# A change to a kernel

A Trainium2 kernel in Tile. Each change is traced through the code before it is run; then its result is given, and at the end why.

## The inputs

From the reference program:

~~~python
D_MODEL = 2048
BATCH = 1
SEQ = 256
DEPTH = 1
DEC_BATCH = 8
DEC_SEQ = 4
PAST_LEN = 2048
PAGE_SIZE = 128
N_META = 16
D_FF = 256 * ((8 * D_MODEL // 3 + 255) // 256)
W_POOL = D_MODEL // 2
W_SSM = D_MODEL // 2
POOL_WINDOWS = (2, 4, 8, 16)
N_POOL_GROUPS = len(POOL_WINDOWS)
POOL_GW = W_POOL // N_POOL_GROUPS
POOL_HIST = max(POOL_WINDOWS) - 1
SSM_GS = 16
N_SSM_GROUPS = W_SSM // SSM_GS
SSM_STATE = 64
W_IN = W_POOL + W_SSM + 2 * D_MODEL
RMS_EPS = 1e-6
kernel_name = "gated_pool_s5_macaron_decoder_step"
~~~

The reference program's inputs, by name, type and shape:

~~~text
x_prompt: float32 [1, 256, 2048]
x_sample: float32 [8, 4, 2048]
state_pool: float32 [1, 8, 15, 1024]
state_ssm_re: float32 [1, 8, 64, 64]
state_ssm_im: float32 [1, 8, 64, 64]
meta_tokens: float32 [16, 2048]
norm_ffn1: float32 [1, 2048]
ffn1_w_gate: float32 [1, 2048, 5632]
ffn1_w_up: float32 [1, 2048, 5632]
ffn1_w_down: float32 [1, 5632, 2048]
norm_mix: float32 [1, 2048]
w_in: float32 [1, 2048, 6144]
b_gate: float32 [1, 4096]
pool_w: float32 [1, 4, 256, 256]
pool_scale: float32 [1, 1024]
ssm_lambda_re: float32 [1, 64, 64]
ssm_lambda_im: float32 [1, 64, 64]
ssm_log_dt: float32 [1, 64]
ssm_b_re: float32 [1, 64, 64, 16]
ssm_b_im: float32 [1, 64, 64, 16]
ssm_c_re: float32 [1, 64, 16, 64]
ssm_c_im: float32 [1, 64, 16, 64]
ssm_d: float32 [1, 1024]
glu_w: float32 [1, 1024, 1024]
glu_b: float32 [1, 1024]
w_branch_a: float32 [1, 1024, 2048]
w_branch_b: float32 [1, 1024, 2048]
w_out: float32 [1, 2048, 2048]
norm_ffn2: float32 [1, 2048]
ffn2_w_gate: float32 [1, 2048, 5632]
ffn2_w_up: float32 [1, 2048, 5632]
ffn2_w_down: float32 [1, 5632, 2048]
final_norm: float32 [2048]
~~~

## The kernel

This version passes the check below. Parts that the changes do not touch are left out, as marked.

~~~python
import math
from contextlib import ExitStack
import concourse.bass as bass
import concourse.tile as tile
from concourse import mybir
from concourse.masks import make_identity
from concourse._compat import with_exitstack
F32 = mybir.dt.float32
F32R = mybir.dt.float32r
I32 = mybir.dt.int32
AF = mybir.ActivationFunctionType
ALU = mybir.AluOpType
PSUM = bass.MemoryType.PSUM
DRAM = bass.MemoryType.DRAM
P = 128
D = 2048
KD = D // P
DFF = 5632
NF = DFF // P
NMETA = 16
NPR = 256
NB = 8
NS = 4
NT = NMETA + NPR + NB * NS
NL = NT - NMETA
S0 = NMETA + NPR
EPS = 1e-6
FC = 4
KC = 4
AHEAD = 2
RAW = 4
SETRATE = 1.0
MIXRATE = 2.2
WP = 1024
KW = WP // P
HIST = 15
WINDOWS = (2, 4, 8, 16)
NJ = 32
JB = 2
NA = S0 // 16
NTV = 16 + NA
PAUSE = 2
BUFS = 6
KUFS = 6
MAGIC = 12582912.0
RSQRT_BITS = 1597463007.0 - 2147483648.0
TOK = [(0, 128), (128, 128), (256, 48)]
VROWS = {"norm_ffn1": (0, 16), "norm_mix": (16, 16), "norm_ffn2": (32, 16), "final_norm": (48, 16),
         "b_gate": (64, 32), "pool_scale": (96, 8), "ssm_d": (104, 8), "glu_b": (112, 8)}
def host_consts():
    import numpy as np
# ... lines 52 to 61 left out
    for b in range(NB):
        s[b, S0 + b * NS] = s[NB + b, S0 + b * NS] = 1.0
    return {"consts": c, "starts": s}
class Ctx:
    pass
def nm(g, s):
    g.uid += 1
    return f"{s}_{g.uid}"
def weight_order():
    def cols(name, c0, kd):
        return [(name, k0, KC, c0) for k0 in range(0, kd, KC)]
    def ffn_order(i):
        out = []
        down = lambda c: [(f"ffn{i}_w_down", c * FC, FC, q * 256) for q in range(8)]
        for p in range(NF // 2):
            out += cols(f"ffn{i}_w_gate", p * 256, KD) + cols(f"ffn{i}_w_up", p * 256, KD)
            if p >= 3 and p % 2 == 1:
                out += down((p - 3) // 2)
        return out + down(NF // FC - 1)
    out = ffn_order(1)
    for p in range(KW // 2):
        out += cols("w_in", WP + p * 256, KD)
    for p in range(KW // 2):
        out += cols("w_in", p * 256, KD)
    out += [("pool_w", 0, 4, 0), ("pool_w", 4, 4, 0)]
    for p in range(KD // 2):
        out += cols("w_in", 2 * WP + p * 256, KD) + cols("w_branch_a", p * 256, KW)
    for p in range(KD // 2):
        out += cols("w_in", 2 * WP + D + p * 256, KD)
    for p in range(KW // 2):
        out += cols("glu_w", p * 256, KW)
    for p in range(KD // 2):
        out += cols("w_branch_b", p * 256, KW)
    for p in range(KD // 2):
        out += cols("w_out", p * 256, KD)
    return out + ffn_order(2)
class Weights:
    def __init__(self, g, pool):
        self.g, self.pool = g, pool
        self.order = weight_order()
        self.raw, self.parts = {}, {}
        self.loaded = self.cut = self.used = 0
    def load(self):
        if self.loaded >= len(self.order):
            return
        g, i = self.g, self.loaded
        name, k0, kk, c0 = self.order[i]
        if name == "pool_w":
            src = g.I[name][0].rearrange("g (k p) c -> p (g k) c", p=P)[:, k0:k0 + kk]
        else:
            src = g.I[name][0][k0 * P:(k0 + kk) * P, c0:c0 + 256].rearrange("(k p) c -> p k c", p=P)
        self.raw[i] = self.pool.tile([P, KC, 256], F32, tag="raw", name=nm(g, "raw"), bufs=RAW)
        g.nc.sync.dma_start(self.raw[i], src)
        self.loaded += 1
    def split(self):
        if self.cut >= len(self.order):
            return
        g, nc, i = self.g, self.g.nc, self.cut
        raw = self.raw.pop(i)
        hi = self.pool.tile([P, KC, 256], F32R, tag="whi", name=nm(g, "whi"), bufs=AHEAD + 1)
        nc.scalar.copy(hi, raw)
        lo = self.pool.tile([P, KC, 256], F32R, tag="wlo", name=nm(g, "wlo"), bufs=AHEAD + 1)
        nc.vector.tensor_tensor(lo, raw, hi.bitcast(F32), ALU.subtract)
        self.parts[i] = hi, lo
        self.cut += 1
    def take(self, *key):
        i = self.used
        assert self.order[i] == key, (self.order[i], key)
        while self.cut < min(i + 1 + AHEAD, len(self.order)):
            if self.loaded <= self.cut:
                self.load()
            self.split()
        while self.loaded < min(self.cut + RAW, len(self.order)):
            self.load()
        self.used += 1
        return self.parts.pop(i)
def setup(ctx, tc, I):
    g = Ctx()
    nc = tc.nc
    g.tc, g.nc, g.I = tc, nc, I
    g.uid = 0
    g.side, g.rate, g.owed, g.post, g.paused = None, 0, 0.0, [], False
    g.dram = ctx.enter_context(tc.tile_pool(name="dram", bufs=1, space=DRAM))
    g.const = ctx.enter_context(tc.tile_pool(name="const", bufs=1))
    g.w = Weights(g, ctx.enter_context(tc.tile_pool(name="wpool", bufs=2)))
    g.act = ctx.enter_context(tc.tile_pool(name="act", bufs=1))
    g.parts = {"X": (g.act, 2 * KD)}
    g.psum = ctx.enter_context(tc.tile_pool(name="psum", bufs=5, space=PSUM))
    g.psaux = ctx.enter_context(tc.tile_pool(name="psaux", bufs=3, space=PSUM))
    g.ident = g.const.tile([P, P], F32, name="ident")
    make_identity(nc, g.ident)
    g.ones = g.const.tile([P, P], F32, name="ones")
    nc.vector.memset(g.ones, 1.0)
    g.vec = g.const.tile([P, 120], F32, name="vec")
    g.hc = g.const.tile([P, NT + NTV + 2], F32, name="hc")
    g.isc = g.dram.tile([32, JB, NT], F32R, name="isc")
    return g
def load_vectors(g, pool):
    nc, I = g.nc, g.I
    vr = pool.tile([P, P], F32, name="vr")
    for name, (r0, n) in VROWS.items():
        src = I[name] if name == "final_norm" else I[name][0]
        nc.scalar.dma_start(vr[r0:r0 + n], src.rearrange("(k p) -> k p", p=P))
    ps = bank(g, "vt", aux=True)
    nc.tensor.transpose(ps[:, :120], vr[:120], g.ident[:120, :120])
    nc.vector.tensor_copy(g.vec, ps[:, :120])
    nc.gpsimd.dma_start(g.hc, I["consts"])
def vcol(g, name, i):
    c = VROWS[name][0] + i
    return g.vec[:, c:c + 1]
def step(g):
    post, g.post = g.post, []
    for f in post:
        f()
    g.owed += g.rate
    while g.owed >= 1.0:
        g.owed -= 1.0
        got = next(g.side, None) if g.side is not None else None
        if got is None:
            g.side = None
        if got == PAUSE:
            g.rate, g.owed, g.paused = 0, 0.0, True
def flush(g):
    post, g.post = g.post, []
    for f in post:
        f()
def drain(g):
    while g.side is not None:
        if next(g.side, None) is None:
            g.side = None
def mm3(g, ps, wh, wl, x, start, stop):
    mm = g.nc.tensor.matmul
    mm(ps, wh, x[0], start=start, stop=False)
    mm(ps, wh, x[1], start=False, stop=False)
    mm(ps, wl, x[0], start=False, stop=stop)
def bank(g, name, aux=False):
    return (g.psaux if aux else g.psum).tile([P, 512], F32, tag="ps", name=nm(g, name))
def part(g, which, n):
    pool, bufs = g.parts[which]
    return pool.tile([P, NT], F32R, tag=which, name=nm(g, which), bufs=bufs)[:, :n]
def split(g, src, n, which, scale=None):
    nc = g.nc
    hi, lo = part(g, which, n), part(g, which, n)
    if scale is None:
        nc.scalar.copy(hi, src)
        nc.vector.tensor_tensor(lo, src, hi.bitcast(F32), ALU.subtract)
    else:
        nc.scalar.activation(hi, src, AF.Copy, scale=scale)
        nc.vector.scalar_tensor_tensor(lo, src, scale, hi.bitcast(F32), ALU.mult, ALU.subtract)
    return hi, lo
class Norm:
    def __init__(self, g, gain, n, which):
        self.g, self.gain, self.n, self.which = g, gain, n, which
        self.x = []
        self.acc = None
        self.r = None
    def add(self, m, xt, add=None):
        self.x.append(split(self.g, xt, self.n, self.which, vcol(self.g, self.gain, m)))
        self.square(m, xt, add)
    def square(self, m, xt, add=None):
        g, n, nc = self.g, self.n, self.g.nc
        if m == 0:
            self.acc = g.act.tile([P, NT], F32, tag="acc", name=nm(g, "acc"))[:, :n]
            nc.scalar.activation(self.acc, xt, AF.Square)
        else:
            sq = g.act.tile([P, NT], F32, tag="sq", name=nm(g, "sq"), bufs=2)[:, :n]
            nc.scalar.activation(sq, xt, AF.Square)
            (add or nc.vector.tensor_tensor)(self.acc, self.acc, sq, ALU.add)
    def toks(self):
        return [(0, P), (P, P), (self.n - P, P)]
    def inverse(self):
        g, nc = self.g, self.g.nc
        ps = bank(g, "ss", aux=True)
        for i, (t0, tn) in enumerate(self.toks()):
            nc.tensor.matmul(ps[:, 2 * i:2 * i + 2], self.acc[:, t0:t0 + tn], g.ones[:, :2], start=True, stop=True)
        y = g.act.tile([P, 3], F32, tag="rt", name=nm(g, "rt"))
        rsqrt(g, y, ps[:, 0:6:2], [P, 3])
        dg = g.act.tile([P, 3, P], F32, tag="dg", name=nm(g, "dg"))
        nc.vector.tensor_tensor(dg, g.ident.unsqueeze(1).to_broadcast([P, 3, P]),
                                y.unsqueeze(2).to_broadcast([P, 3, P]), ALU.mult)
        pr = bank(g, "rb", aux=True)
        for i, (t0, tn) in enumerate(self.toks()):
            nc.tensor.matmul(pr[:, t0:t0 + tn], g.ones, dg[:, i], start=True, stop=True)
        return pr[:, :self.n]
    def finish(self):
        self.r = self.g.act.tile([P, NT], F32, tag="rs_y", name=nm(self.g, "rs_y"), bufs=1)[:, :self.n]
        self.g.nc.vector.tensor_copy(self.r, self.inverse())
    def scaled(self, xts, pool):
        g, n, nc = self.g, self.n, self.g.nc
        pr = self.inverse()
        for m, xt in enumerate(xts):
            xn = pool.tile([P, NT], F32, tag="gs", name=nm(g, "xn"), bufs=2)[:, :n]
            nc.vector.scalar_tensor_tensor(xn, xt, vcol(g, self.gain, m), pr, ALU.mult, ALU.mult)
            self.x.append(split(g, xn, n, self.which))
def rsqrt(g, y, src, shape):
    V = g.nc.vector
    v, t = (g.act.tile(shape, F32, tag=f"rv{i}", name=nm(g, "rv")) for i in range(2))
    q = g.act.tile(shape, I32, tag="rq", name=nm(g, "rq"))
    V.tensor_scalar(v, src, 1.0 / D, EPS, ALU.mult, ALU.add)
    V.tensor_scalar(q, v.bitcast(I32), -0.5, RSQRT_BITS, ALU.mult, ALU.add)
    V.tensor_scalar(v, v, 0.5, None, ALU.mult)
    cur = q.bitcast(F32)
    for _ in range(3):
        V.tensor_tensor(t, cur, cur, ALU.mult)
        V.tensor_tensor(t, t, v, ALU.mult)
        V.scalar_tensor_tensor(y, t, 1.5, cur, ALU.subtract, ALU.mult)
        cur = y
def load_x(g, tp, norm):
    nc, I = g.nc, g.I
    xp = I["x_prompt"][0]
    xs = I["x_sample"].rearrange("b s d -> (b s) d")
    Q = KC * P
    tks = []
    def fetch(c):
        cs = slice(c * Q, (c + 1) * Q)
        tk = [tp.tile([P, Q], F32, tag=f"tok{i}", name=nm(g, "tok"), bufs=2) for i in range(3)]
        nc.sync.dma_start(tk[0][0:NMETA], I["meta_tokens"][:, cs])
        nc.sync.dma_start(tk[0][NMETA:P], xp[0:P - NMETA, cs])
        nc.sync.dma_start(tk[1], xp[P - NMETA:2 * P - NMETA, cs])
        nc.sync.dma_start(tk[2][0:NMETA], xp[2 * P - NMETA:NPR, cs])
        nc.sync.dma_start(tk[2][NMETA:48], xs[:, cs])
        tks.append(tk)
    def turn(c):
        for f in range(KC):
            m = c * KC + f
            ps = bank(g, "tx", aux=True)
            for i, (t0, tn) in enumerate(TOK):
                nc.tensor.transpose(ps[:, t0:t0 + tn], tks[c][i][:tn, f * P:(f + 1) * P], g.ident[:tn, :tn])
            norm.add(m, ps[:, :NT], nc.gpsimd.tensor_tensor)
            nc.vector.tensor_copy(g.x[m], ps[:, :NT])
    return fetch, turn
def proj(g, name, c0, xs, n, kd, before=None):
    ps = [bank(g, "pj")[:, :n] for _ in range(2)]
    for k0 in range(0, kd, KC):
        if before is not None:
            before(k0 // KC)
        wh, wl = g.w.take(name, k0, KC, c0)
        for kk in range(KC):
            k = k0 + kk
            for f in range(2):
                fs = slice(f * P, (f + 1) * P)
                mm3(g, ps[f], wh[:, kk, fs], wl[:, kk, fs], xs[k], k == 0, k == kd - 1)
        step(g)
    return ps
def ffn(g, pool, norm, i, hpart, done, before=None):
    nc, n = g.nc, norm.n
    h = []
    nchunk = NF // FC
    def gate_up(p):
        gs = []
        pg = proj(g, f"ffn{i}_w_gate", p * 256, norm.x, n, KD, before if p == 0 else None)
        def gated():
            if norm.r is None:
                norm.finish()
            for ps in pg:
                t = pool.tile([P, NT], F32, tag="gs", name=nm(g, "gs"), bufs=2)[:, :n]
                nc.vector.tensor_tensor(t, ps, norm.r, ALU.mult)
                nc.scalar.activation(t, t, AF.Silu)
                gs.append(t)
        g.post.append(gated)
        pu = proj(g, f"ffn{i}_w_up", p * 256, norm.x, n, KD)
        def upped():
            for f, ps in enumerate(pu):
                us = pool.tile([P, NT], F32, tag="us", name=nm(g, "us"), bufs=2)[:, :n]
                nc.vector.tensor_tensor(us, ps, norm.r, ALU.mult)
                nc.vector.tensor_tensor(us, us, gs[f], ALU.mult)
                h.append(split(g, us, n, hpart))
        g.post.append(upped)
    def added(m, ps):
        xm = g.x[m][:, NT - n:]
        nc.vector.scalar_tensor_tensor(xm, ps, 0.5, xm, ALU.mult, ALU.add)
    def down(c):
        for q in range(8):
            wh, wl = g.w.take(f"ffn{i}_w_down", c * FC, FC, q * 256)
            for dd in range(2):
                ds_ = slice(dd * P, (dd + 1) * P)
# ... lines 338 to 340 left out
                def out(m=q * 2 + dd, ps=ps):
                    added(m, ps)
                    if c == nchunk - 1:
                        done(m)
                if dd == 0:
                    first = out
            step(g)
            g.post += [first, out]
    for p in range(NF // 2):
        gate_up(p)
        if p >= 3 and p % 2 == 1:
            down((p - 3) // 2)
    down(nchunk - 1)
def dexp(g, pool, dst, src):
    nc = g.nc
    shape = [P, NJ]
    a, n, q, rd = (pool.tile(shape, F32, tag=f"ex{i}", name=nm(g, "ex")) for i in range(4))
    ni = pool.tile(shape, I32, tag="exi", name=nm(g, "exi"))
    nc.vector.tensor_scalar(a, src, -100.0, 89.0, ALU.max, ALU.min)
    nc.vector.tensor_scalar(n, a, 1.4426950408889634, MAGIC, ALU.mult, ALU.add)
    nc.vector.tensor_scalar(n, n, MAGIC, -127.0, ALU.subtract, ALU.max)
    nc.vector.scalar_tensor_tensor(rd, n, -0.693359375, a, ALU.mult, ALU.add)
    nc.vector.scalar_tensor_tensor(rd, n, 2.12194440e-4, rd, ALU.mult, ALU.add)
# ... lines 364 to 370 left out
def ssm_setup(g):
    nc, I, tc = g.nc, g.I, g.tc
    V = nc.vector
    tt, ts_, stt = V.tensor_tensor, V.tensor_scalar, V.scalar_tensor_tensor
    C = g.const
    g.rdec = C.tile([P, NJ], F32, name="rdec")
    g.clhs = [C.tile([P, NJ, 32], F32, name=f"clhs{i}") for i in range(3)]
    g.esc = [g.dram.tile([P, 3, JB, NT], F32, name=f"esc{b}") for b in range(NJ // JB)]
    g.bsc = [g.dram.tile([P, 3 * JB, P], F32R, name=f"bsc{b}") for b in range(NJ // JB)]
    tv = g.hc[:, NT:NT + NTV]
    with ExitStack() as cs_:
        sp = cs_.enter_context(tc.tile_pool(name="ssmset", bufs=1))
        T = lambda name, shape, **k: sp.tile(shape, F32, name=nm(g, name), tag=name, **k)
# ... lines 384 to 390 left out
        ps = bank(g, "pt", aux=True)
# ... lines 392 to 400 left out
        ts_(f, th, 1.0 / (2 * math.pi), MAGIC, ALU.mult, ALU.add)
        ts_(f, f, MAGIC, None, ALU.subtract)
        for c in (-6.28125, -1.934051513671875e-3, -1.2556659146019e-06):
            stt(th, f, c, th, ALU.mult, ALU.add)
        ts_(f, th, 1.0 / (2 * math.pi), None, ALU.mult)
        ts_(fh, f, 1.5 * 2.0 ** 11, 1.5 * 2.0 ** 11, ALU.add, ALU.subtract)
        tt(f, f, fh, ALU.subtract)
        lbr, lbi, cr, ci, dn, t0 = (T(f"l{i}", [P, NJ]) for i in range(6))
        nr = T("nr", [P, NJ])
        yield 1
        c1 = ExitStack()
        sp = c1.enter_context(tc.tile_pool(name="ssmtab", bufs=1))
        T = lambda name, shape, **k: sp.tile(shape, F32, name=nm(g, name), tag=name, **k)
        Tr, Ti = T("Tr", [P, NJ, NTV]), T("Ti", [P, NJ, NTV])
        HJ = NJ // 2
        for hf in range(2):
# ... lines 417 to 420 left out
            tt(u, fh[:, js].unsqueeze(2).to_broadcast(sh), tvb, ALU.mult)
            ts_(v, u, MAGIC, MAGIC, ALU.add, ALU.subtract)
            tt(u, u, v, ALU.subtract)
            tt(v, f[:, js].unsqueeze(2).to_broadcast(sh), tvb, ALU.mult)
            tt(u, u, v, ALU.add)
            yield 1
            ts_(n4, u, 4.0, MAGIC, ALU.mult, ALU.add)
            ts_(n4, n4, MAGIC, None, ALU.subtract)
            stt(u, n4, -0.25, u, ALU.mult, ALU.add)
            ts_(u, u, 2 * math.pi, None, ALU.mult)
# ... lines 431 to 442 left out
            a_, b_ = y2, v
            stt(b_, n4, -1.0, n4, ALU.mult, ALU.min)
            ts_(a_, b_, 1.0, None, ALU.add)
            stt(b_, b_, 2.0, n4, ALU.add, ALU.mult)
            tr, ti = Tr[:, js], Ti[:, js]
            tt(tr, c_, a_, ALU.mult)
            tt(n4, u, b_, ALU.mult)
            tt(tr, tr, n4, ALU.subtract)
            yield 1
            tt(ti, u, a_, ALU.mult)
# ... lines 453 to 456 left out
        for b in range(NJ // JB):
# ... lines 458 to 460 left out
            er, es, ed = ee[:, 0], ee[:, 1], ee[:, 2]
            for e, x0, y0, x1, y1, op in ((er, Tr, Tr, Ti, Ti, ALU.subtract), (e0, Tr, Ti, Ti, Tr, ALU.add)):
                for jj in range(JB):
                    j = b * JB + jj
                    lo3 = lambda t: t[:, j, 0:16].unsqueeze(1).to_broadcast(s3)
                    hi3 = lambda t: t[:, j, 16:NTV].unsqueeze(2).to_broadcast(s3)
                    f3 = lambda t: t[:, jj, :S0].rearrange("p (a b) -> p a b", b=16)
                    tt(f3(e), hi3(x0), lo3(y0), ALU.mult)
                    tt(f3(t2), hi3(x1), lo3(y1), ALU.mult)
                    yield 1
                tt(e[:, :, :S0], e[:, :, :S0], t2[:, :, :S0], op)
                yield 1
            tt(es[:, :, :S0], er[:, :, :S0], e0[:, :, :S0], ALU.add)
            yield 1
            tt(ed[:, :, :S0], er[:, :, :S0], e0[:, :, :S0], ALU.subtract)
            for k in range(3):
                for jj in range(JB):
                    nc.scalar.copy(ee[:, k, jj, S0:].rearrange("p (b s) -> p b s", s=NS),
                                   ee[:, k, jj, 0:NS].unsqueeze(1).to_broadcast([P, NB, NS]))
            nc.gpsimd.dma_start(g.esc[b], ee)
            yield 1
        tt(lbr, g.rdec, Tr[:, :, 1], ALU.mult)
        tt(lbi, g.rdec, Ti[:, :, 1], ALU.mult)
        tt(dn, lr, lr, ALU.mult)
        tt(t0, li, li, ALU.mult)
        tt(dn, dn, t0, ALU.add)
        V.reciprocal(dn, dn)
        ts_(nr, lbr, 1.0, None, ALU.subtract)
        tt(cr, nr, lr, ALU.mult)
        tt(t0, lbi, li, ALU.mult)
# ... lines 491 to 493 left out
        tt(t0, nr, li, ALU.mult)
        tt(ci, ci, t0, ALU.subtract)
        tt(ci, ci, dn, ALU.mult)
        c1.close()
        sp = cs_.enter_context(tc.tile_pool(name="ssmmat", bufs=1))
        T = lambda name, shape, **k: sp.tile(shape, F32, name=nm(g, name), tag=name, **k)
        h0 = [T(f"h0{i}", [P, NB, NJ]) for i in range(2)]
        for i, name in enumerate(("state_ssm_re", "state_ssm_im")):
            src = I[name][0].rearrange("b (j a) p -> (b j) (a p)", a=2)
            hrs = []
            for q in range(2):
                hr = T("hr", [P, P], bufs=4)
                nc.gpsimd.dma_start(hr, src[q * P:(q + 1) * P])
                hrs.append(hr)
            yield 1
            yield 1
            ps = bank(g, "h0", aux=True)
            for q, hr in enumerate(hrs):
                nc.tensor.transpose(ps[:, q * P:(q + 1) * P], hr, g.ident)
            V.tensor_copy(h0[i].rearrange("p b j -> p (b j)"), ps[:, :256])
# ... lines 514 to 517 left out
        tt(t8, h0[1], bc(lbi), ALU.mult)
        tt(ah[0], ah[0], t8, ALU.subtract)
        yield 1
        tt(ah[1], h0[1], bc(lbr), ALU.mult)
# ... lines 522 to 525 left out
        SB = [P, NJ, 16]
        bb = [T(f"bb{i}", SB) for i in range(2)]
        for i, name in enumerate(("ssm_b_re", "ssm_b_im")):
            nc.gpsimd.dma_start(bb[i], I[name][0].rearrange("(j a) p c -> (a p) j c", a=2))
        bc = lambda t: t.unsqueeze(2).to_broadcast(SB)
# ... lines 531 to 533 left out
        tt(m2, bb[1], bc(ci), ALU.mult)
        tt(bx[0], m1, m2, ALU.subtract)
        yield 1
        tt(m1, bb[0], bc(ci), ALU.mult)
# ... lines 538 to 542 left out
        cs = [T(f"cs{i}", [P, 8, 64]) for i in range(3)]
        for i, name in enumerate(("ssm_c_im", "ssm_c_re")):
            nc.gpsimd.dma_start(cs[2 - i], I[name][0].rearrange("(i g) c p -> (g c) i p", i=8))
        tt(cs[0], cs[1], cs[2], ALU.subtract)
        yield 1
        cx = [T(f"cx{i}", [P, 8, 2, 64]) for i in range(3)]
# ... lines 549 to 552 left out
        G = 4
        bds = {}
        def spread(h, i):
            if i == 0:
                bds[h] = T("bd", [P, G, 3, P], bufs=2)
                nc.gpsimd.memset(bds[h], 0.0)
            hj = slice(h * G, (h + 1) * G)
            bv = bds[h][:, :, i, :96].rearrange("p j (r a c) -> p j r a c", r=3, a=2)
            for a in range(2):
                for r in range(3):
                    nc.scalar.copy(bv[a * 64:(a + 1) * 64, :, r, a], bx[i][a * 64:(a + 1) * 64, hj])
            for r in range(2):
                nc.scalar.copy(bds[h][:, :, i, 96 + r * NB:96 + (r + 1) * NB], ah[i][:, :, hj].rearrange("p b j -> p j b"))
        def turned(h, q, jj, bl):
            ps = bank(g, "bt", aux=True)
            for i in range(3):
                nc.tensor.transpose(ps[:, i * P:(i + 1) * P], bds[h][:, q * JB + jj, i], g.ident)
            b3 = bl[:, jj * 3:jj * 3 + 3].rearrange("p i s -> p (i s)")
            nc.scalar.copy(b3, ps[:, :3 * P])
            tt(b3[64:96 + NB], ps[64:96 + NB, :3 * P], b3[64:96 + NB].bitcast(F32), ALU.subtract)
        for h in range(NJ // G + 1):
            if h < NJ // G:
# ... lines 575 to 577 left out
            if h >= 1:
                for q in range(G // JB):
                    bl = sp.tile([P, 3 * JB, P], F32R, name=nm(g, "bl"), tag="bl", bufs=2)
# ... lines 581 to 586 left out
        indr = sp.tile([32, JB, NT], F32R, name="indr")
# ... lines 588 to 599 left out
class Scan:
    def __init__(self, g, sp, usc, stk):
        self.g, self.sp, self.usc, self.up = g, sp, usc, stk
        self.st = g.mix.tile([P, 2, NB + 1, NJ], F32, name="states")
        self.stk = [sp.tile([P, JB, NT], F32R, name=f"stk{i}") for i in range(2)]
        for t in self.stk:
            g.nc.gpsimd.dma_start(t[96:], g.isc)
        self.sparts = []
        self.yps = {}
    def tile(self, name, bufs):
        return self.sp.tile([P, JB, NT], F32, tag=name, name=nm(self.g, name), bufs=bufs)
    def load(self, sb):
        g, sp, nc = self.g, self.sp, self.g.nc
        i, half = divmod(sb, 4 // JB)
        ee = sp.tile([P, 3, JB, NT], F32, tag="ee", name=nm(g, "ee"), bufs=2)
        bl = sp.tile([P, 3 * JB, P], F32R, tag="bl", name=nm(g, "bl"), bufs=1)
        nc.gpsimd.dma_start(self.stk[sb % 2][:96], self.up[i][half * JB:(half + 1) * JB].rearrange("j r t -> r j t"))
        nc.gpsimd.dma_start(bl, g.bsc[sb])
        nc.gpsimd.dma_start(ee, g.esc[sb])
        if half == 0:
            self.u = sp.tile([P, NL], F32, tag="u", name=nm(g, "u"), bufs=2)
            nc.gpsimd.dma_start(self.u, self.usc[i])
        return dict(ee=ee, bl=bl, bu={}, u=self.u)
    def into(self, sb, s, k):
        ri, jj = ((2, 0), (2, 1), (1, 0), (1, 1), (0, 0), (0, 1))[k]
        if jj == 0:
            s["bu"][ri] = self.tile("bu", BUFS)
        ps = bank(self.g, "bu", aux=True)[:, :NT]
        self.g.nc.tensor.matmul(ps, s["bl"][:, jj * 3 + ri], self.stk[sb % 2][:, jj], start=True, stop=True)
        self.g.nc.scalar.copy(s["bu"][ri][:, jj], ps)
    def outof(self, sb, s):
        g = self.g
        i, half = divmod(sb, 4 // JB)
        if half == 0:
            self.yps[i] = bank(g, "yps", aux=True)[:, :NL]
        for jj in range(JB):
            o = (half * JB + jj) * 32
            for k, h in enumerate((2, 1, 0)):
                g.nc.tensor.matmul(self.yps[i][o:o + 32], g.clhs[h][:, sb * JB + jj], s["k"][h][:, jj, NMETA:],
                                   start=k == 0, stop=k == 2)
    def act(self, i, u):
        g, nc = self.g, self.g.nc
        y = g.act.tile([P, NT], F32, tag="acc", name=nm(g, "gy"))[:, :NL]
        w = g.act.tile([P, NT], F32, tag="rs_y", name=nm(g, "gw"))[:, :NL]
# ... lines 644 to 647 left out
        nc.scalar.activation(w, w, AF.Sigmoid, scale=2.0 * 0.044715 * math.sqrt(2.0 / math.pi))
# ... lines 649 to 652 left out
    def rows(self, sb, s):
        g, nc = self.g, self.g.nc
        tt = nc.vector.tensor_tensor
        scan = lambda o, f, x: nc.vector.tensor_tensor_scan(fl(o), fl(f), fl(x), 0.0, ALU.mult, ALU.add)
        fl = lambda x: x.rearrange("p j t -> p (j t)")
        L = lambda x: x[:, :, NMETA:]
# ... lines 659 to 661 left out
        d0 = self.tile("d0", 1)
# ... lines 663 to 665 left out
        k1, k3, k2 = (self.tile("kk", KUFS) for _ in range(3))
# ... lines 667 to 669 left out
        def states():
            for ri, h in enumerate((k2, k3)):
                tt(self.st[:, ri, :, js].rearrange("p k j -> p j k"), k1[:, :, S0 - 1::NS], h[:, :, S0 - 1::NS],
                   ALU.subtract)
# ... lines 674 to 713 left out
    def store(self, O, sp):
        g, nc = self.g, self.g.nc
        for ri in range(2):
            src = self.st[:, ri].rearrange("p k j -> p (k j)")
            sm = O[6 + ri][0].rearrange("b (j a) p -> (b j) (a p)", a=2)
            pm = O[4 + ri][0, 0].rearrange("(j a) p -> j (a p)", a=2)
            for c0, cn, dst in ((0, NJ, pm), (NJ, P, sm[0:P]), (NJ + P, P, sm[P:2 * P])):
                ps = bank(g, "so", aux=True)
                nc.tensor.transpose(ps[:cn, :P], src[:, c0:c0 + cn], g.ident)
                so = sp.tile([P, P], F32, tag="so", name=nm(g, "so"), bufs=2)
                nc.scalar.copy(so[:cn], ps[:cn, :P])
                nc.gpsimd.dma_start(dst, so[:cn])
                yield 1
class Pool:
    def __init__(self, g, O):
        self.g, self.O = g, O
        pool, bufs = g.parts["Y"]
        T = lambda: pool.tile([P, NT], F32, tag="Y", name=nm(g, "pt"), bufs=bufs)
        self.u, self.d = T(), T()
        self.s = [T(), T()]
        LE = HIST + NS
        cut = lambda t, k: t[:, k * NB * LE:(k + 1) * NB * LE].rearrange("p (b t) -> p b t", t=LE)
        t1, t2 = T(), T()
        self.e, self.f = cut(t1, 0), [cut(t1, 1), cut(t2, 0)]
        self.LE = LE
        self.hist = {}
    def fetch(self, i):
        g = self.g
        h = g.mix.tile([NB * HIST, P], F32, tag="hist", name=nm(g, "hist"), bufs=2)
        g.nc.gpsimd.dma_start(h, g.I["state_pool"][0].rearrange("b t w -> (b t) w")[:, i * P:(i + 1) * P])
        self.hist[i] = h
    def tile(self, i, ps):
        g, nc, O = self.g, self.g.nc, self.O
        tt, stt = nc.vector.tensor_tensor, nc.vector.scalar_tensor_tensor
        w = WINDOWS[i // 2]
        u, d, LE = self.u, self.d[:, :NL], self.LE
        th = bank(g, "ph", aux=True)
        nc.tensor.transpose(th[:, :NB * HIST], self.hist.pop(i), g.ident[:NB * HIST, :NB * HIST])
        nc.scalar.copy(u, ps)
        e = self.e
        nc.scalar.copy(e[:, :, :HIST], th[:, :NB * HIST].rearrange("p (b t) -> p b t", t=HIST))
        nc.scalar.copy(e[:, :, HIST:], ps[:, S0:].rearrange("p (b s) -> p b s", s=NS))
        s, es, k, a = u, e, 1, 0
        while k < w:
            s2, e2 = self.s[a], self.f[a]
            tt(s2[:, 2 * k - 1:S0], s[:, 2 * k - 1:S0], s[:, k - 1:S0 - k], ALU.add)
            tt(e2[:, :, 2 * k - 1:], es[:, :, 2 * k - 1:], es[:, :, k - 1:LE - k], ALU.add)
            s, es, k, a = s2, e2, 2 * k, a ^ 1
        stt(d[:, :NPR], s[:, NMETA:S0], 1.0 / w, u[:, NMETA:S0], ALU.mult, ALU.subtract)
        stt(d[:, NPR:].rearrange("p (b s) -> p b s", s=NS), es[:, :, HIST:], 1.0 / w, e[:, :, HIST:],
            ALU.mult, ALU.subtract)
        tp = bank(g, "po", aux=True)
        nt = NT - (S0 - HIST)
        nc.tensor.transpose(tp[:nt, :P], u[:, S0 - HIST:], g.ident)
        up = g.mix.tile([nt, P], F32, tag="up", name=nm(g, "up"), bufs=2)
        nc.scalar.copy(up, tp[:nt, :P])
        cs = slice(i * P, (i + 1) * P)
        nc.gpsimd.dma_start(O[2][0, 0, :, cs], up[:HIST])
        nc.gpsimd.dma_start(O[3][0, :, HIST - NS:, cs], up[HIST:])
        return split(g, d, NL, "Y")
def mixer(g, norm, O):
    nc = g.nc
    live = [(a[:, NMETA:], b[:, NMETA:]) for a, b in norm.x]
    msc = [g.dram.tile([P, NL], F32, name=f"msc{m}") for m in range(KD)]
    gsc = [g.dram.tile([P, NL], F32, name=f"gsc{m}") for m in range(KD)]
    usc, stks, merged = [], [], []
    Z = lambda: g.act.tile([P, NT], F32, tag="sq", name=nm(g, "z"), bufs=2)[:, :NL]
    def u_in(i, ps):
        u = Z_(i)
        nc.scalar.copy(u, ps[:, NMETA:])
        hi = g.act.tile([P, NT], F32R, tag="acc", name=nm(g, "uh"))
        lo = g.act.tile([P, NT], F32R, tag="rs_y", name=nm(g, "ul"))
        nc.scalar.copy(hi, ps)
        nc.vector.tensor_tensor(lo, ps, hi.bitcast(F32), ALU.subtract)
        uk = g.dram.tile([P, NL], F32, name=nm(g, "usc"))
        nc.sync.dma_start(uk, u)
        stk = g.dram.tile([4, 96, NT], F32R, name=nm(g, "stk"))
        for k, x in enumerate((hi, lo, hi)):
            nc.gpsimd.dma_start(stk[:, k * 32:(k + 1) * 32], x)
        usc.append(uk)
        stks.append(stk)
    Z_ = lambda i: Z()
    def gate(ps, c):
        z = Z()
        nc.scalar.activation(z, ps, AF.Sigmoid, bias=vcol(g, "b_gate", c))
        return z
    with ExitStack() as cm:
        g.mix = cm.enter_context(g.tc.tile_pool(name="mix", bufs=1))
        with ExitStack() as cs:
            sp = cs.enter_context(g.tc.tile_pool(name="scan", bufs=1))
            scan = Scan(g, sp, usc, stks)
            pool = Pool(g, O)
            for p in range(KW // 2):
                ps = proj(g, "w_in", WP + p * 256, norm.x, NT, KD)
                g.post += [lambda i=2 * p + f, q=ps[f]: u_in(i, q) for f in range(2)]
                if p == 0:
                    g.side, g.rate = scan.run(), MIXRATE
                    g.owed = -2 * MIXRATE
            dparts, aparts = [], []
            for p in range(KW // 2):
                for f in range(2):
                    pool.fetch(2 * p + f)
                ps = proj(g, "w_in", p * 256, norm.x, NT, KD)
                g.post += [lambda i=2 * p + f, q=ps[f]: dparts.append(pool.tile(i, q)) for f in range(2)]
            flush(g)
            nc.gpsimd.dma_start(O[3][0, :, :HIST - NS], g.I["state_pool"][0, :, NS:])
            for q in range(4):
                if q % 2 == 0:
                    wh, wl = g.w.take("pool_w", 2 * q, 4, 0)
                for f in range(2):
                    ps = bank(g, "pw")[:, :NL]
                    for k in range(2):
                        fs = slice(f * P, (f + 1) * P)
                        kk = 2 * (q % 2) + k
                        mm3(g, ps, wh[:, kk, fs], wl[:, kk, fs], dparts[2 * q + k], k == 0, k == 1)
                    g.post.append(lambda i=2 * q + f, ps=ps: aparts.append(
                        split(g, ps, NL, "Y", vcol(g, "pool_scale", i))))
                    if f == 1:
                        step(g)
            for p in range(KD // 2):
                pg = proj(g, "w_in", 2 * WP + p * 256, live, NL, KD)
                z = []
                g.post.append(lambda: z.extend(gate(pg[f], 2 * p + f) for f in range(2)))
                pa = proj(g, "w_branch_a", p * 256, aparts, NL, KW)
                def gated(p=p, z=z, pa=pa):
                    for f in range(2):
                        nc.vector.tensor_tensor(z[f], pa[f], z[f], ALU.mult)
                        nc.sync.dma_start(msc[2 * p + f], z[f])
                g.post.append(gated)
            for p in range(KD // 2):
                pg = proj(g, "w_in", 2 * WP + D + p * 256, live, NL, KD)
                def gated(p=p, pg=pg):
                    for f in range(2):
                        nc.sync.dma_start(gsc[2 * p + f], gate(pg[f], KD + 2 * p + f))
                g.post.append(gated)
            flush(g)
            drain(g)
        g.side, g.rate = scan.store(O, g.mix), 0.5
        s2 = []
        for p in range(KW // 2):
            ps = proj(g, "glu_w", p * 256, scan.sparts, NL, KW)
            def glu(p=p, ps=ps):
                for f in range(2):
                    m = 2 * p + f
                    z, y = Z(), g.mix.tile([P, NL], F32, tag="ma", name=nm(g, "y"), bufs=3)
                    hi, lo = scan.sparts[m]
                    nc.scalar.activation(z, ps[f], AF.Sigmoid, bias=vcol(g, "glu_b", m))
                    nc.vector.tensor_tensor(y, hi.bitcast(F32), lo.bitcast(F32), ALU.add)
                    nc.vector.tensor_tensor(y, y, z, ALU.mult)
                    s2.append(split(g, y, NL, "Y"))
            g.post.append(glu)
        for p in range(KD // 2):
            T = lambda name: g.mix.tile([P, NL], F32, tag=name, name=nm(g, name), bufs=3)
            zm = []
            for f in range(2):
                z, ma = T("zb"), T("ma")
                nc.gpsimd.dma_start(z, gsc[2 * p + f])
                nc.gpsimd.dma_start(ma, msc[2 * p + f])
                zm.append((z, ma))
            ps = proj(g, "w_branch_b", p * 256, s2, NL, KW)
            def merge(ps=ps, zm=zm):
                for f, (z, ma) in enumerate(zm):
                    nc.vector.tensor_tensor(z, ps[f], z, ALU.mult)
                    nc.vector.tensor_tensor(z, z, ma, ALU.add)
                    merged.append(split(g, z, NL, "X"))
            g.post.append(merge)
        return merged, cm.pop_all()
def final(g, ctx, O):
    nc = g.nc
    yp = ctx.enter_context(g.tc.tile_pool(name="yout", bufs=1))
    toks = ((0, P), (P, P), (2 * P, NB * NS))
    ys = [yp.tile([tn, D], F32, name=f"y{i}") for i, (t0, tn) in enumerate(toks)]
    norm = Norm(g, "final_norm", NL, "Y")
    held = []
    def done(m):
        xm = g.x[m][:, NMETA:]
        norm.square(m, xm)
        xg = yp.tile([P, NL], F32, tag="xg", name=nm(g, "xg"), bufs=4)
        nc.scalar.activation(xg, xm, AF.Copy, scale=vcol(g, "final_norm", m))
        held.append(xg)
        if m % 4 == 3:
            four = list(held)
            held.clear()
            def turn():
                for i, (t0, tn) in enumerate(toks):
                    ps = bank(g, "ty", aux=True)
                    for q in range(4):
                        nc.tensor.transpose(ps[:tn, q * P:(q + 1) * P], four[q][:, t0:t0 + tn], g.ident)
                    eng = nc.scalar.copy if i == 0 else nc.vector.tensor_copy
                    eng(ys[i][:, (m - 3) * P:(m + 1) * P], ps[:tn])
            g.post.append(turn)
    def close():
        ss = yp.tile([P, 3], F32, name="ssq")
        nc.vector.memset(ss, 1.0)
        ps = bank(g, "ssq", aux=True)
        for i, (t0, tn) in enumerate(toks):
            nc.tensor.matmul(ps[:tn, 2 * i:2 * i + 2], norm.acc[:, t0:t0 + tn], g.ones[:, :2], start=True, stop=True)
            nc.vector.tensor_copy(ss[:tn, i:i + 1], ps[:tn, 2 * i:2 * i + 1])
        r = yp.tile([P, 3], F32, name="fr")
        rsqrt(g, r, ss, [P, 3])
        dst = (O[0][0, 0:P], O[0][0, P:2 * P], O[1].rearrange("b s d -> (b s) d"))
        for i, (t0, tn) in enumerate(toks):
            for q in range(2):
                y = ys[i][:, q * 1024:(q + 1) * 1024]
                if q == 0:
                    nc.vector.tensor_scalar(y, y, r[:tn, i:i + 1], None, ALU.mult)
                else:
                    nc.scalar.activation(y, y, AF.Copy, scale=r[:tn, i:i + 1])
                nc.sync.dma_start(dst[i][:, q * 1024:(q + 1) * 1024], y)
    return done, close
def body(ctx, tc, I, O):
    ctx.enter_context(tc.manual_schedule())
    g = setup(ctx, tc, I)
    nc = g.nc
    n1 = Norm(g, "norm_ffn1", NT, "X")
    n2 = Norm(g, "norm_mix", NT, "X")
    xsc = [g.dram.tile([P, NL], F32, name=f"xsc{m}") for m in range(KD)]
    with ExitStack() as c1:
        xpool = c1.enter_context(tc.tile_pool(name="xp1", bufs=1))
        fpool = c1.enter_context(tc.tile_pool(name="ffn1", bufs=1))
        g.parts["H"] = (fpool, 4 * FC)
        g.x = [xpool.tile([P, NT], F32, tag="x", name=f"x{m}", bufs=KD) for m in range(KD)]
        ct = ExitStack()
        tp = ct.enter_context(tc.tile_pool(name="tok", bufs=1))
        load_vectors(g, tp)
        fetch, turn = load_x(g, tp, n1)
        fetch(0)
        g.w.load()
        fetch(1)
        turn(0)
        g.w.load()
        def before(c):
            if c == 0:
                g.w.split()
            if c + 2 < 4:
                fetch(c + 2)
            if c + 1 < 4:
                turn(c + 1)
            if c == 3:
                ct.close()
                g.side, g.rate = ssm_setup(g), SETRATE
        def done(m):
            n2.square(m, g.x[m])
            nc.gpsimd.dma_start(xsc[m], g.x[m][:, NMETA:])
        ffn(g, fpool, n1, 1, "H", done, before)
        flush(g)
        g.rate = 0
        while not g.paused and next(g.side) != PAUSE:
            pass
        n2.scaled(g.x, fpool)
        drain(g)
    ypool = ctx.enter_context(tc.tile_pool(name="acty", bufs=1))
    g.parts["Y"] = (ypool, 2 * KD)
    merged, cm = mixer(g, n2, O)
    with ExitStack() as c2:
        c2.enter_context(cm)
        xpool = c2.enter_context(tc.tile_pool(name="xp2", bufs=1))
        fpool = c2.enter_context(tc.tile_pool(name="ffn2", bufs=1))
        n3 = Norm(g, "norm_ffn2", NL, "Y")
        g.x = [xpool.tile([P, NT], F32, tag="x", name=f"xx{m}", bufs=KD) for m in range(KD)]
        for m in range(KD):
            nc.gpsimd.dma_start(g.x[m][:, NMETA:], xsc[m])
        for p in range(KD // 2):
            ps = proj(g, "w_out", p * 256, merged, NL, KD)
            def out(p=p, ps=ps):
                for f in range(2):
                    xm = g.x[2 * p + f][:, NMETA:]
                    nc.vector.tensor_tensor(xm, ps[f], xm, ALU.add)
                    n3.add(2 * p + f, xm)
            g.post.append(out)
        done, close = final(g, c2, O)
        ffn(g, fpool, n3, 2, "X", done)
        flush(g)
        flush(g)
        close()
INS = ["x_prompt", "x_sample", "state_pool", "state_ssm_re", "state_ssm_im", "meta_tokens",
       "norm_ffn1", "ffn1_w_gate", "ffn1_w_up", "ffn1_w_down", "norm_mix", "w_in", "b_gate", "pool_w",
       "pool_scale", "ssm_lambda_re", "ssm_lambda_im", "ssm_log_dt", "ssm_b_re", "ssm_b_im", "ssm_c_re",
       "ssm_c_im", "ssm_d", "glu_w", "glu_b", "w_branch_a", "w_branch_b", "w_out", "norm_ffn2",
       "ffn2_w_gate", "ffn2_w_up", "ffn2_w_down", "final_norm"]
OUTS = [(1, NPR, D), (NB, NS, D), (1, 1, HIST, WP), (1, NB, HIST, WP),
        (1, 1, 64, 64), (1, 1, 64, 64), (1, NB, 64, 64), (1, NB, 64, 64)]
def kernel(**inputs):
# ... lines 997 to 1002 left out
    I = {n: nc.dram_tensor(f"in_{n}", a.shape, mybir.dt.from_np(a.dtype), kind="ExternalInput").ap()
         for n, a in arrays.items()}
    O = [nc.dram_tensor(f"out_{i}", s, F32, kind="ExternalOutput").ap() for i, s in enumerate(OUTS)]
    with tile.TileContext(nc) as tc, ExitStack() as ctx:
        body(ctx, tc, I, O)
    r = run_bass_kernel_spmd(nc, [{f"in_{n}": a for n, a in arrays.items()}], core_ids=[0])
    return tuple(r.results[0][f"out_{i}"] for i in range(len(OUTS)))
~~~

## The check

Each version is built for the chip and then run in the instruction-level simulator with its race detector on. The run must end, and the outputs must be finite and agree with the reference within bounds. A version can fail by a data race, a semaphore race, a deadlock, NaN or inf, wrong values, a read of memory that it has not written, or a refusal by the build. The simulator fills memory that was never written with NaN and refuses most reads of bytes that still belong to an earlier tile. Tile gives a tile its slot at its first write; tiles of one tag take their slots in the order in which the code first writes them, while other ready work may be reordered; a deadlock over slots is found when the kernel is built.

## Change 1, to the kernel above

~~~diff
--- before.py
+++ after.py
@@ -27,7 +27,7 @@
 EPS = 1e-6
 FC = 4
 KC = 4
-AHEAD = 2
+AHEAD = 1
 RAW = 4
 SETRATE = 1.0
 MIXRATE = 2.2
@@ -100,7 +100,7 @@
         self.g, self.pool = g, pool
         self.order = weight_order()
         self.raw, self.parts = {}, {}
-        self.loaded = self.cut = self.used = 0
+        self.loaded = self.nhi = self.nlo = self.used = 0
     def load(self):
         if self.loaded >= len(self.order):
             return
@@ -113,26 +113,24 @@
         self.raw[i] = self.pool.tile([P, KC, 256], F32, tag="raw", name=nm(g, "raw"), bufs=RAW)
         g.nc.sync.dma_start(self.raw[i], src)
         self.loaded += 1
-    def split(self):
-        if self.cut >= len(self.order):
-            return
-        g, nc, i = self.g, self.g.nc, self.cut
-        raw = self.raw.pop(i)
-        hi = self.pool.tile([P, KC, 256], F32R, tag="whi", name=nm(g, "whi"), bufs=AHEAD + 1)
-        nc.scalar.copy(hi, raw)
-        lo = self.pool.tile([P, KC, 256], F32R, tag="wlo", name=nm(g, "wlo"), bufs=AHEAD + 1)
-        nc.vector.tensor_tensor(lo, raw, hi.bitcast(F32), ALU.subtract)
-        self.parts[i] = hi, lo
-        self.cut += 1
+    def high(self):
+        i = self.nhi
+        if i < len(self.order):
+            hi = self.pool.tile([P, KC, 256], F32R, tag="whi", name=nm(self.g, "whi"), bufs=AHEAD + 2)
+            self.g.nc.scalar.copy(hi, self.raw[i])
+            self.parts[i] = hi
+            self.nhi += 1
+    def low(self):
+        i = self.nlo
+        if i < len(self.order):
+            raw, hi = self.raw.pop(i), self.parts[i]
+            lo = self.pool.tile([P, KC, 256], F32R, tag="wlo", name=nm(self.g, "wlo"), bufs=AHEAD + 2)
+            self.g.nc.vector.tensor_tensor(lo, raw, hi.bitcast(F32), ALU.subtract)
+            self.parts[i] = hi, lo
+            self.nlo += 1
     def take(self, *key):
         i = self.used
-        assert self.order[i] == key, (self.order[i], key)
-        while self.cut < min(i + 1 + AHEAD, len(self.order)):
-            if self.loaded <= self.cut:
-                self.load()
-            self.split()
-        while self.loaded < min(self.cut + RAW, len(self.order)):
-            self.load()
+        assert self.order[i] == key and self.nlo > i, (self.order[i], key)
         self.used += 1
         return self.parts.pop(i)
 def setup(ctx, tc, I):
@@ -170,9 +168,10 @@
     c = VROWS[name][0] + i
     return g.vec[:, c:c + 1]
 def step(g):
-    post, g.post = g.post, []
-    for f in post:
-        f()
+    g.w.high()
+    flush(g)
+    g.w.low()
+    g.w.load()
     g.owed += g.rate
     while g.owed >= 1.0:
         g.owed -= 1.0
@@ -209,6 +208,14 @@
         nc.scalar.activation(hi, src, AF.Copy, scale=scale)
         nc.vector.scalar_tensor_tensor(lo, src, scale, hi.bitcast(F32), ALU.mult, ALU.subtract)
     return hi, lo
+def splits(g, srcs, n, which):
+    nc = g.nc
+    out = [(part(g, which, n), part(g, which, n)) for _ in srcs]
+    for (hi, lo), src in zip(out, srcs):
+        nc.scalar.copy(hi, src)
+    for (hi, lo), src in zip(out, srcs):
+        nc.vector.tensor_tensor(lo, src, hi.bitcast(F32), ALU.subtract)
+    return out
 class Norm:
     def __init__(self, g, gain, n, which):
         self.g, self.gain, self.n, self.which = g, gain, n, which
@@ -321,11 +328,12 @@
         g.post.append(gated)
         pu = proj(g, f"ffn{i}_w_up", p * 256, norm.x, n, KD)
         def upped():
-            for f, ps in enumerate(pu):
-                us = pool.tile([P, NT], F32, tag="us", name=nm(g, "us"), bufs=2)[:, :n]
-                nc.vector.tensor_tensor(us, ps, norm.r, ALU.mult)
-                nc.vector.tensor_tensor(us, us, gs[f], ALU.mult)
-                h.append(split(g, us, n, hpart))
+            us = [pool.tile([P, NT], F32, tag="us", name=nm(g, "us"), bufs=2)[:, :n] for _ in range(2)]
+            for f in range(2):
+                nc.vector.tensor_tensor(us[f], pu[f], norm.r, ALU.mult)
+            for f in range(2):
+                nc.vector.tensor_tensor(us[f], us[f], gs[f], ALU.mult)
+            h.extend(splits(g, us, n, hpart))
         g.post.append(upped)
     def added(m, ps):
         xm = g.x[m][:, NT - n:]
@@ -473,12 +481,12 @@
             tt(es[:, :, :S0], er[:, :, :S0], e0[:, :, :S0], ALU.add)
             yield 1
             tt(ed[:, :, :S0], er[:, :, :S0], e0[:, :, :S0], ALU.subtract)
+            yield 1
             for k in range(3):
                 for jj in range(JB):
                     nc.scalar.copy(ee[:, k, jj, S0:].rearrange("p (b s) -> p b s", s=NS),
                                    ee[:, k, jj, 0:NS].unsqueeze(1).to_broadcast([P, NB, NS]))
             nc.gpsimd.dma_start(g.esc[b], ee)
-            yield 1
         tt(lbr, g.rdec, Tr[:, :, 1], ALU.mult)
         tt(lbi, g.rdec, Ti[:, :, 1], ALU.mult)
         tt(dn, lr, lr, ALU.mult)
@@ -828,8 +836,8 @@
                         mm3(g, ps, wh[:, kk, fs], wl[:, kk, fs], dparts[2 * q + k], k == 0, k == 1)
                     g.post.append(lambda i=2 * q + f, ps=ps: aparts.append(
                         split(g, ps, NL, "Y", vcol(g, "pool_scale", i))))
-                    if f == 1:
-                        step(g)
+                if q % 2:
+                    step(g)
             for p in range(KD // 2):
                 pg = proj(g, "w_in", 2 * WP + p * 256, live, NL, KD)
                 z = []
@@ -853,14 +861,15 @@
         for p in range(KW // 2):
             ps = proj(g, "glu_w", p * 256, scan.sparts, NL, KW)
             def glu(p=p, ps=ps):
+                z, y = [Z() for _ in range(2)], [g.mix.tile([P, NL], F32, tag="ma", name=nm(g, "y"), bufs=3) for _ in range(2)]
                 for f in range(2):
                     m = 2 * p + f
-                    z, y = Z(), g.mix.tile([P, NL], F32, tag="ma", name=nm(g, "y"), bufs=3)
                     hi, lo = scan.sparts[m]
-                    nc.scalar.activation(z, ps[f], AF.Sigmoid, bias=vcol(g, "glu_b", m))
-                    nc.vector.tensor_tensor(y, hi.bitcast(F32), lo.bitcast(F32), ALU.add)
-                    nc.vector.tensor_tensor(y, y, z, ALU.mult)
-                    s2.append(split(g, y, NL, "Y"))
+                    nc.scalar.activation(z[f], ps[f], AF.Sigmoid, bias=vcol(g, "glu_b", m))
+                    nc.vector.tensor_tensor(y[f], hi.bitcast(F32), lo.bitcast(F32), ALU.add)
+                for f in range(2):
+                    nc.vector.tensor_tensor(y[f], y[f], z[f], ALU.mult)
+                s2.extend(splits(g, y, NL, "Y"))
             g.post.append(glu)
         for p in range(KD // 2):
             T = lambda name: g.mix.tile([P, NL], F32, tag=name, name=nm(g, name), bufs=3)
@@ -875,7 +884,7 @@
                 for f, (z, ma) in enumerate(zm):
                     nc.vector.tensor_tensor(z, ps[f], z, ALU.mult)
                     nc.vector.tensor_tensor(z, z, ma, ALU.add)
-                    merged.append(split(g, z, NL, "X"))
+                merged.extend(splits(g, [z for z, _ in zm], NL, "X"))
             g.post.append(merge)
         return merged, cm.pop_all()
 def final(g, ctx, O):
@@ -941,12 +950,17 @@
         g.w.load()
         fetch(1)
         turn(0)
+        g.w.high()
+        g.w.low()
         g.w.load()
         def before(c):
             if c == 0:
-                g.w.split()
-            if c + 2 < 4:
-                fetch(c + 2)
+                fetch(2)
+                g.w.load()
+                fetch(3)
+                g.w.load()
+                g.w.high()
+                g.w.low()
             if c + 1 < 4:
                 turn(c + 1)
             if c == 3:
~~~

### Trace

1. The diff, hunk by hunk.
 - `AHEAD` goes from 2 to 1.
 - `split` becomes `high` and `low`, with tags `whi` and `wlo` at `AHEAD + 2` buffers. `take` no longer loads or splits.
 - `step` runs `high`, `flush`, `low`, `load`.
 - New `splits` allocates all parts, then does all copies, then all subtractions.
 - `upped` keeps two `us` tiles live together.
 - In `ssm_setup` one yield moves ahead of the `ee` copies.
 - `pool_w`: a step happens on odd q only, so four `pw` banks are pending.
 - `glu` keeps two `z` (tag `sq`) and two `y` (tag `ma`, bufs=3) live together.
 - `merge` splits both results after the loop.
 - `body` starts the weights by hand, and `fetch(3)` moves into `before(0)`.

2. Does the weight count hold? Before the first take: load 0, hi0/lo0, load 1, then in `before(0)` load 2, load 3, hi1/lo1. So nlo=2 and loaded=4. Step i makes hi/lo i+2 and loads i+4. Take i sees nlo=i+2, so `self.nlo > i` holds. At the end the `len(self.order)` tests stop each counter. For a middle trip, i=100, the step splits raw 102, which was loaded at step 98. raw 104 reuses the slot of raw 100, last read by lo100 at step 98.

3. Does every take have one step? `proj` has one each per k0, and `down` has one each per q. `pool_w` takes at q=0 and 2 and steps at q=1 and 3. That matches, where four steps would have overrun the slots.

4. Slots of `whi`: hi(i+2) has its first write at step i and needs the slot of hi(i-1). That tile's matmuls were issued before step i-1. Three slots hold i, i+1, i+2. The byte total is the same as before, since 1+2 = 2+1.

5. `pool_w` banks: q=0 and q=1 write four `pw` banks before the flush, and `psum` has 5. The earlier projections were emptied by `flush(g)`. The second group needs banks freed by the readers that the first step issued. The lambdas bind `i` and `ps` by default arguments. This one closes.

6. Does `fetch(3)` before `turn(1)` lock? Each `tok{i}` has bufs=2. `fetch(2)` takes the slots of `fetch(0)`, whose readers in `turn(0)` are issued. `fetch(3)` takes those of `fetch(1)`, whose readers come in `turn(1)`, later in the code. The waiting queue is sync. Behind it stands load 3. `turn(1)` needs the data of `fetch(1)` (earlier on sync), aux banks, TensorE, ACT, DVE and GpSimd, and hi1/lo1 ahead of it need only raw 1. None of these needs load 3 or `fetch(3)`. The cross-engine wait therefore ends. The same shape exists in `branch_b`: the loads of `ma` for p=1 need a slot that `merge(0)`, later in the code, frees.

7. `upped`: tag `us` has bufs=2 and exactly two are live. For the next pair, us[0] needs the old us[0], whose last read is its subtraction, already issued. `splits` writes hi0, hi1, lo0, lo1, four new H tiles out of 16. p=3 fills 13 to 16; p=4's `upped` runs after all of `down(0)`'s matmuls. No fault there.

8. The `ssm_setup` yield only changes what stands between the DVE `ed` subtraction and the ACT copies. `ee` stays the same tile and its DMA still follows the copies. It is harmless.

9. `glu` for p=0..2: `z` uses both `sq` slots, which are free again after the multiplications. `y` uses two of three `ma` slots. y0 and y1 take two, y2 the third, y3 the slot of y0, whose subtraction is issued earlier. These trips go through.

10. `glu` for p=3: when does it run? It is appended after `proj(g, "glu_w", ...)` of p=3, and no flush stands between that and the next loop. So it runs in the first `step` of `proj(g, "w_branch_b", 0, ...)`. Before that proj, the loop issues `nc.gpsimd.dma_start(ma, msc[2 * p + f])` for f=0 and 1. These are first writes of two `ma` tiles, ma0 and ma1, taking two of three slots.

11. The `ma` slots then, in first-write order: ma0, ma1, y6, y7. y6 takes the third slot by `tensor_tensor(y[0], hi, lo, ADD)`. y7 is first written by the same line at f=1 and needs a fourth slot. Who can free one? The slot of y6 is freed after `tensor_tensor(y[f], y[f], z[f], MULT)` and both reads in `splits`; the multiplication and the subtraction are DVE instructions after the y7 addition. The slots of ma0 and ma1 are freed by `tensor_tensor(z, z, ma, ALU.add)` in `merge(0)`, also on DVE and later, and behind the branch_b matmuls. Those read `xs[k]` for k=6 and 7, that is s2[6] and s2[7], made from y6 and y7.

12. Could the old code meet this? There y6 was added, multiplied and split before the addition of y7, so y7 took y6's slot with all readers ahead of it. The regrouped loop removes exactly that property.

13. Could reordering save it? If y6's multiplication and split were moved ahead of y7's addition, the slot would free. But `body` enters `tc.manual_schedule()`, which suggests that code order is kept per engine. The Trainium skill's PSUM page states that the VectorE queue is strict FIFO, so a blocked addition holds what follows it. Unlike step 6, the waiter and the releaser are on one engine.

14. `merge`: the `zb` and `ma` reads finish on the same calls, and `splits` writes only X tiles, 32 in total. It allocates no `zb` or `ma`, so no further cycle. Left-out lines in `down`, `act`, `rows` and `run` do not bear on the `ma` tag in this interval, as the printed allocations show.

15. Weighing: weight counters, PSUM banks and the token prefetch hold. The one fault is the tag `ma` at the last `glu`: four tiles wanted with three slots, the fourth's first write ahead of every releaser on DVE. It is independent of timing. The forecast is a slot deadlock found when the kernel is built; the remaining doubt is whether the scheduler may move y6's multiplication forward.

Verdict before the run: it deadlocks (chance of passing: 7 in 100).

### Result

The version deadlocked.

~~~text
DeadlockException: Deadlock detected!
Tile y_2488_15754 (needed by I-15758, InstTensorTensor from kernel.py::869) is waiting for a slot of tag 'ma' of pool 'mix' (bufs=3); all of that tag's slots are held by ma_2479_15716, ma_2481_15720, y_2487_15753.
Tile raw_2512_15858 (needed by I-15859, InstDMACopy from kernel.py::114) is waiting for a slot of tag 'raw' of pool 'wpool' (bufs=4); all of that tag's slots are held by raw_2472_15678, raw_2477_15713, raw_2494_15771, raw_2499_15806.
If the tiles on a line above must be live at the same time, raise bufs= for their tag or give some of them another tag.
  line 1020, in kernel: with tile.TileContext(nc) as tc, ExitStack() as ctx:
~~~

## Trying a fix

Step 11 found it: y_2488 is its y7; ma_2479, ma_2481 and y_2487 are ma0, ma1 and y6, filling bufs=3. The raw_2512 line follows: its slot waits for a `low` behind y7 on VectorE. The second `y` needs a slot outside `ma`; `zb` has one, equally sized.

~~~diff
--- before.py
+++ after.py
@@ -862,5 +862,6 @@
             ps = proj(g, "glu_w", p * 256, scan.sparts, NL, KW)
             def glu(p=p, ps=ps):
-                z, y = [Z() for _ in range(2)], [g.mix.tile([P, NL], F32, tag="ma", name=nm(g, "y"), bufs=3) for _ in range(2)]
+                z = [Z() for _ in range(2)]
+                y = [g.mix.tile([P, NL], F32, tag=t, name=nm(g, "y"), bufs=3) for t in ("ma", "zb")]
                 for f in range(2):
                     m = 2 * p + f
~~~

At the last `glu`, `ma` holds two loads and y6, and `zb` holds two loads and y7: three each, so both additions can issue. Later loads reuse the slots of y6 and y7 after their subtractions, or wait for `merge(0)`, which needs nothing queued behind those loads. Both tags keep shape and bufs=3, so no bytes are added. The remaining risk is a second fault in the `w_out` or second FFN part, hidden until now. Chance of passing: 88 in 100.

The patched version passed the check.

The run confirms that the last `glu` can issue both additions and that nothing behind it fails the check; the patched version was not run on a chip. The patch cures the fault and keeps the regrouped loop and the buffer counts. It gives up a spare `zb` slot: a later `z` load may wait for the split of y[1]. A `flush(g)` between the `glu_w` and `w_branch_b` loops would let the last `glu` write its tiles before the two `ma` loads; that version was not run.

## Why change 1 failed

Tile gives a slot at the first write, in code order within a tag, and under `tc.manual_schedule()` each engine keeps code order, so a first write placed ahead of each release that could serve it on its own queue cannot proceed. Here the additions, the products and the subtractions of `glu` and the addition of `merge(0)` all stand on VectorE. Before the change the loop finished the product and the split of the first `y` before it wrote the second, so a slot was always on its way back.

On a chip. The build stops while the instructions are being ordered, so no program exists and nothing reaches a chip.

The trace in hindsight. Steps 10 to 12 decided it: the delayed `glu`, the two `ma` prefetches and the fourth tile. Step 3 holds as well: the old code stepped on `if f == 1`, four times, and with two takes that would leave hi/lo two further ahead for good, four live pairs against three slots. Step 13 left open whether `manual_schedule()` keeps code order; the result settles that the product of y6 was not moved forward. Step 14 needs one precision: `ma` is last read by the addition in `merge`, but a `zb` tile is read again after it, by the copy and the subtraction in `splits`; its conclusion that `merge` adds no cycle stands. The patched version passes with that order unchanged, because the second `y` no longer asks for an `ma` slot.

To carry over. When a per-item loop is regrouped so that two tiles of one tag live together, count every holder of that tag at the moment the deferred closure really runs, including prefetches that later code issues before it.
